# A change to a kernel

A Trainium2 kernel in Tile. Each change is traced through the code before it is run; then its result is given, and at the end why.

## The inputs

From the reference program:

~~~python
D_MODEL = 1024
BATCH = 1
SEQ = 2048
DEPTH = 1
HEAD_DIM = 64
RWKV_HEADS = 8
RWKV_WIDTH = RWKV_HEADS * HEAD_DIM
DECAY_LORA = 32
AAA_LORA = 32
ATTN_HEADS = 8
ATTN_WIDTH = ATTN_HEADS * HEAD_DIM
MIX_WIDTH = RWKV_WIDTH + ATTN_WIDTH
Q_RANK = 256
KV_RANK = 128
IDX_HEADS = 4
IDX_DIM = 64
TOPK_MAX = 256
Q_BLOCK = 128
NORM_EPS = 1e-6
LN_EPS = 1e-5
GN_EPS = 64e-5
SHIFT_SIZES = [RWKV_WIDTH, RWKV_WIDTH, RWKV_WIDTH, DECAY_LORA, AAA_LORA]
SHIFT_COLS = sum(SHIFT_SIZES)
IN_SIZES = [SHIFT_COLS, RWKV_WIDTH, Q_RANK, KV_RANK, IDX_DIM, IDX_HEADS, ATTN_WIDTH]
IN_COLS = sum(IN_SIZES)
SHIFT_SPLITS = np.cumsum(SHIFT_SIZES)[:-1].tolist()
IN_SPLITS = np.cumsum(IN_SIZES)[:-1].tolist()
kernel_name = "hymba_rwkv7_dsa_hybrid"
_drawn_inputs = setup_inputs
def setup_inputs(seed: int = 0) -> dict:
    key = jax.random.key(seed)
    ks = jax.random.split(key, 24)
    L = DEPTH
    f32 = jnp.float32
    nrm = lambda k, shape, scale: scale * jax.random.normal(k, shape, f32)
    gain = lambda k, shape: 1.0 + 0.05 * jax.random.normal(k, shape, f32)
    hd = (L, RWKV_HEADS, HEAD_DIM)
    return {
        "x": nrm(ks[0], (BATCH, SEQ, D_MODEL), 1.0),
        "norm_g": gain(ks[1], (L, D_MODEL)),
        "w_in": nrm(ks[2], (L, D_MODEL, IN_COLS), D_MODEL ** -0.5),
        "mu_shift": jax.random.uniform(ks[3], (L, SHIFT_COLS), f32),
        "w0": jax.random.uniform(ks[4], (L, RWKV_WIDTH), f32, -2.0, 2.0),
        "w_up": nrm(ks[5], (L, DECAY_LORA, RWKV_WIDTH), 0.5 * DECAY_LORA ** -0.5),
        "a0": nrm(ks[6], (L, RWKV_WIDTH), 0.5),
        "a_up": nrm(ks[7], (L, AAA_LORA, RWKV_WIDTH), 0.5 * AAA_LORA ** -0.5),
        "k_k": 0.85 + 0.05 * jax.random.normal(ks[8], hd, f32),
        "k_a": gain(ks[9], hd),
        "r_k": nrm(ks[10], hd, 0.1),
        "gn_g": gain(ks[11], hd),
        "gn_b": nrm(ks[12], hd, 0.02),
        "q_norm_g": gain(ks[13], (L, Q_RANK)),
        "kv_norm_g": gain(ks[14], (L, KV_RANK)),
        "w_uq": nrm(ks[15], (L, Q_RANK, ATTN_WIDTH), Q_RANK ** -0.5),
        "w_uk": nrm(ks[16], (L, ATTN_HEADS, KV_RANK, HEAD_DIM), KV_RANK ** -0.5),
        "w_uv": nrm(ks[17], (L, ATTN_HEADS, KV_RANK, HEAD_DIM), KV_RANK ** -0.5),
        "w_qidx": nrm(ks[18], (L, Q_RANK, IDX_HEADS * IDX_DIM), Q_RANK ** -0.5),
        "kidx_g": gain(ks[19], (L, IDX_DIM)),
        "kidx_b": nrm(ks[20], (L, IDX_DIM), 0.02),
        "w_out": nrm(ks[21], (L, MIX_WIDTH, D_MODEL), MIX_WIDTH ** -0.5),
        "final_g": gain(ks[22], (D_MODEL,)),
    }
def setup_inputs(seed=0):
    import zlib
    import numpy as np
    out = dict(_drawn_inputs(seed))
    spreads = {}
    factors = {'k_k': 200.0,
     'gn_g': 9.408,
     'gn_b': 24.479,
     'q_norm_g': 6.994,
     'kv_norm_g': 8.0,
     'kidx_g': 7.665,
     'kidx_b': 8.0,
     'w_up': 2.828,
     'k_a': 2.845,
     'r_k': 2.78}
    for name, (base, spread) in spreads.items():
        noise = np.random.default_rng([zlib.crc32(name.encode()), seed]).standard_normal(out[name].shape)
        drawn = base * np.exp(spread * noise) if base else spread * noise
        out[name] = __import__('jax').numpy.asarray(drawn.astype(out[name].dtype))
    for name, factor in factors.items():
        out[name] = (out[name] * factor).astype(out[name].dtype)
    return out
~~~

## The kernel

This version passes the check below. Parts that the changes do not touch are left out, as marked.

~~~python
from contextlib import ExitStack, contextmanager
import concourse.bass as bass
import concourse.tile as tile
from concourse import mybir
from concourse._compat import with_exitstack
F32 = mybir.dt.float32
F32R = mybir.dt.float32r
BF16 = mybir.dt.bfloat16
I32 = mybir.dt.int32
U16 = mybir.dt.uint16
F16 = mybir.dt.float16
AF = mybir.ActivationFunctionType
OP = mybir.AluOpType
AX = mybir.AxisListType
PSUM = bass.MemoryType.PSUM
T = 2048
D = 1024
NB = 16
NG = 4
KD = 8
HD = 64
NP = 4
TOPK = 256.0
BIG = 2.0 ** 100
STEPS = 12
LOW = -3.0e38
DEC = 0.6065306597126334
C_R, C_K, C_V, C_WD, C_GR, C_QD, C_KV, C_KI, C_WI, C_GA = (
    0, 512, 1024, 1536, 1600, 2112, 2368, 2496, 2560, 2564)
@with_exitstack
def kernel_body(ctx: ExitStack, tc: tile.TileContext, x, norm_g, w_in, mu_shift, w0, w_up, a0, a_up,
# ... lines 32 to 34 left out
    V, S, G, PE = nc.vector, nc.scalar, nc.gpsimd, nc.tensor
    dma = nc.sync.dma_start
    uid = [0]
    def nm(s):
        uid[0] += 1
        return f"{s}_{uid[0]}"
    consts = ctx.enter_context(tc.tile_pool(name="consts", bufs=1))
    def const(shape, dt, name):
        return consts.tile(shape, dt, name=name, tag=name)
    def dram(shape, dt, name):
        return tc.dram_tile(shape, dt, name=name)
# ... lines 46 to 56 left out
    def on_act(b):
        return b % 2 == 0
# ... lines 59 to 72 left out
    def colvec(ap, n, name):
        t = const([128, n], F32, name)
        dma(t, ap.rearrange("(n p) -> p n", p=128))
        return t
# ... lines 77 to 102 left out
    def rpow(out_ap, in_ap):
        G.tensor_tensor(out_ap, in_ap, mhalf[:in_ap.shape[0], :in_ap.shape[-1]], op=OP.pow)
    def f32(ap):
        return ap.bitcast(F32)
    @contextmanager
    def later():
        old = tc.cur_priority
        tc.cur_priority = old + 1000000
        yield
        tc.cur_priority = old
    def pools(stack, name, side):
        return (stack.enter_context(tc.tile_pool(name=name, bufs=1, side=side, reuse_waits="tile")),
                stack.enter_context(tc.tile_pool(name=name + "p", bufs=1, side=side, space=PSUM, reuse_waits="tile")))
    with ExitStack() as left, ExitStack() as right:
        env = dict(locals())
        with ExitStack() as sl:
            env["ps_"], env["pss"] = pools(sl, "pS", "left")
            with ExitStack() as sr:
                env["pa"], env["ps"] = pools(sr, "pX", "right")
# ... lines 122 to 133 left out
    with tc.tile_pool(name="pB", bufs=1) as pb, tc.tile_pool(name="pBp", bufs=1, space=PSUM) as pbp:
        any_bad = pb.tile([128, 1], F32, name="any_bad", tag="any_bad")
        V.tensor_reduce(any_bad, bad, axis=AX.X, op=OP.max)
        rows = pbp.tile([1, 1], F32, name="rows", tag="rows")
        PE.matmul(rows, any_bad, ones1, start=True, stop=True)
        flag = pb.tile([1, 1], I32, name="flag", tag="flag")
# ... lines 140 to 143 left out
    if dbg:
        for n in dbg:
            v = locals().get(n)
            for i, t in enumerate(v if isinstance(v, list) else [v]):
# ... lines 148 to 151 left out
                o = nc.dram_tensor(f"dbg_{n}_{i}", list(t.shape), t.dtype, kind="ExternalOutput").ap()
                dma(o, t)
class NS:
    def __init__(self, d):
        self.__dict__.update(d)
def picker(e, tls, KI, wi_a, wi_s, fast):
# ... lines 158 to 161 left out
    def setup_s():
# ... lines 163 to 172 left out
        for b in range(2):
            mk = tls([128, T], BF16, "mk", 2)
            if b:
                V.memset(mk[:, 0:128], 0.0)
            V.tensor_scalar(mk[:, b * 128:(b + 1) * 128], cmask, 0.0, -BIG, op0=OP.is_lt, op1=OP.mult)
            dma(e.d_mask[b], mk[:, :(b + 1) * 128])
    def queries(j):
        cq = []
        for i in range(2):
            c = tls([128, 2, 256], F32R, f"cq{i}")
            G.dma_start(c, e.d_cq[i][:, :, j * 256:(j + 1) * 256])
            cq.append(c)
        qh = tls([128, 4, 256], F32R, "qh")
        ql = tls([128, 4, 256], F32R, "ql")
        for hp in range(2):
            pq = e.pss.tile([128, 2, 256], F32, name=nm("lg"), tag="lg", bufs=2)
            for h in range(2):
                for k in range(2):
                    wh = wqh[:, k, 2 * hp + h].rearrange("p a b -> p (a b)")
                    wl = wql[:, k, 2 * hp + h].rearrange("p a b -> p (a b)")
                    PE.matmul(pq[:, h], wh, cq[0][:, k], start=k == 0, stop=False)
                    PE.matmul(pq[:, h], wh, cq[1][:, k], start=False, stop=False)
                    PE.matmul(pq[:, h], wl, cq[0][:, k], start=False, stop=k == 1)
            sl = slice(2 * hp, 2 * hp + 2)
            S.activation(qh[:, sl], pq, AF.Copy)
            V.tensor_tensor(ql[:, sl], pq, f32(qh)[:, sl], op=OP.subtract)
        return qh, ql
    def scores(b, qh, ql):
# ... lines 201 to 203 left out
        for c0 in range(0, n, 512):
            w = min(512, n - c0)
            wp = max(w, 256)
            for h in range(4):
                lg = e.pss.tile([128, 512], F32, name=nm("lg"), tag="lg", bufs=2)
# ... lines 209 to 223 left out
    def setup_fast():
        for i in range(STEPS + 1):
            V.memset(halves[:, i:i + 1], 0.5 ** (i + 1))
        V.memset(powers[:, 0:1], -1.0)
        V.memset(powers[:, 1:3], -2.0 / 3.0)
        for i in range(8):
            V.memset(iota8[:, i:i + 1], i + 1.0)
    def quick(b, xs, on_act):
        n = (b + 1) * 128
        TE = G if on_act else V
        x16 = tls([128, T], F16, "x16", 2)
        mk = tls([128, T], BF16, "mk", 2)
        eq = tls([128, T], BF16, "eq", 1)
        xm = tls([128, T], F32, "xm", 1)
        st = tls([128, 64], F32, "st", 3)
        def col(i, w=1):
            return st[:, i:i + w]
# ... lines 241 to 262 left out
        for i in range(STEPS):
            TE.tensor_scalar(col(24), col(9), col(9), col(9), op0=OP.mult, op1=OP.mult)
            c, thr = col(25), TOPK
            if on_act:
                S.activation(mk[:, :n], x16[:, :n], AF.Sign, bias=col(24), accum_out=c)
                thr = 2 * TOPK - n
            else:
                V.tensor_scalar(mk[:, :n], x16[:, :n], col(24), 0.0, op0=OP.is_ge, op1=OP.add, accum_out=c)
            TE.tensor_scalar(col(26), c, thr, col(10 + i), op0=OP.is_ge, op1=OP.mult)
            if i < STEPS - 1:
# ... lines 273 to 275 left out
        if on_act:
            TE.tensor_scalar(col(24), col(24), -1.0, None, op0=OP.mult)
        V.tensor_scalar(mk[:, :n], x16[:, :n], col(24), 0.0, op0=OP.is_ge, op1=OP.add, accum_out=col(27))
        V.scalar_tensor_tensor(xm[:, :n], mk[:, :n], -BIG, xs[:, :n], op0=OP.mult, op1=OP.add)
        V.max(out=col(32, 8), in_=xm[:, :n])
        G.tensor_scalar(col(28), col(27), -1.0, TOPK, op0=OP.mult, op1=OP.add)
# ... lines 282 to 288 left out
        G.tensor_scalar(col(50), col(48), 0.5, None, op0=OP.is_lt)
        V.tensor_scalar(mk[:, :n], xs[:, :n], th, -BIG, op0=OP.is_lt, op1=OP.mult)
        V.tensor_scalar(eq[:, :n], xs[:, :n], th, -BIG, op0=OP.is_equal, op1=OP.mult)
        V.tensor_tensor_scan(xm[:, :n], eq[:, :n], eq[:, :n], 0.0, OP.add, OP.bypass)
        V.tensor_scalar(e.bad[:, b:b + 1], xm[:, n - 1:n], col(49), col(50), op0=OP.is_gt, op1=OP.max)
        V.scalar_tensor_tensor(eq[:, :n], xm[:, :n], col(49), eq[:, :n], op0=OP.is_lt, op1=OP.mult)
        V.tensor_tensor(mk[:, :n], mk[:, :n], eq[:, :n], op=OP.add)
        dma(e.d_mask[b], mk[:, :n])
    def exact(b, xs, on_act):
        n = (b + 1) * 128
        top = tls([128, T], U16, "top", 2)
        low = tls([128, T], U16, "low", 2)
        mk = tls([128, T], BF16, "mk", 2)
        for c0 in range(0, n, 512):
            w = min(512, n - c0)
# ... lines 304 to 311 left out
        def col(i):
            return st[:, i:i + 1]
        def search(data, cnt0, cand, thr, res):
            V.memset(col(cand), 0.5 - 32768.0 if on_act else 32768.0)
            for i in range(16):
                bit = float(2 ** (15 - i))
                c = col(cnt0 + i)
                if on_act:
                    S.activation(mk[:, :n], data[:, :n], AF.Sign, bias=col(cand), accum_out=c)
                    bit = -bit
                else:
                    V.tensor_scalar(mk[:, :n], data[:, :n], col(cand), 0.0, op0=OP.is_ge, op1=OP.add, accum_out=c)
                (G if on_act else V).tensor_scalar(col(90), c, thr, -bit, op0=OP.is_lt, op1=OP.mult)
                (G if on_act else V).tensor_scalar(col(cand), col(90), col(cand), bit / 2 if i < 15 else 0.0,
# ... lines 326 to 330 left out
        def rejected(cnt0, thr, res):
            c = st[:, cnt0:cnt0 + 16]
            if on_act:
                V.tensor_scalar(c, c, float(n), 0.5, op0=OP.add, op1=OP.mult)
            V.scalar_tensor_tensor(c, c, thr, c, op0=OP.is_lt, op1=OP.mult)
            V.tensor_reduce(col(res), c, axis=AX.X, op=OP.max)
# ... lines 337 to 355 left out
        for i, c0 in enumerate(range(0, n, 512)):
# ... lines 357 to 366 left out
            V.scalar_tensor_tensor(eq[:, :w], pf[:, :w], col(41), eq[:, :w], op0=OP.is_lt, op1=OP.mult)
            V.tensor_tensor(mk[:, c0:c0 + w], lt[:, :w], eq[:, :w], op=OP.add)
        dma(e.d_mask[b], mk[:, :n])
    def choose(js):
        for j in js:
            qh, ql = queries(j)
            for b in (2 * j, 2 * j + 1):
                xs = scores(b, qh, ql)
                with e.later():
                    (quick if fast else exact)(b, xs, e.on_act(b))
                yield
    def setup():
        setup_s()
        if fast:
            setup_fast()
    return setup, choose
def again(env):
    e = NS(env)
    with ExitStack() as st:
        e.ps_, e.pss = e.pools(st, "pS", "left")
        def tls(shape, dt, tag, bufs=1):
            return e.ps_.tile(shape, dt, name=e.nm(tag), tag=tag, bufs=bufs)
        KI = tls([128, T], F32R, "KI")
# ... lines 390 to 402 left out
def phase_as(env):
# ... lines 404 to 407 left out
    def tl(shape, dt, tag, bufs=1):
        return pa.tile(shape, dt, name=nm(tag), tag=tag, bufs=bufs)
    def pst(shape, tag, bufs=1):
        return ps.tile(shape, F32, name=nm(tag), tag=tag, bufs=bufs)
    def t2(dt=F32):
        return tl([128, 512], dt, "t2", 6)
    def tls(shape, dt, tag, bufs=1):
        return e.ps_.tile(shape, dt, name=nm(tag), tag=tag, bufs=bufs)
    gb = tl([128, D], F32, "gb")
    dma(gb, bass.AP(tensor=e.norm_g.tensor, offset=e.norm_g.offset, ap=[[0, 128], [1, D]]))
    KI = tls([128, T], F32R, "KI")
# ... lines 419 to 424 left out
    def lora_weights():
        raw = tl([128, KD, 128], F32, "wraw", 1).rearrange("p a b -> p (a b)").rearrange("p (a b) -> p a b", a=2)
        V.memset(raw, 0.0)
        for s in (0, 64):
            dma(raw[s:s + 32, 0, :], e.w_up[0])
            dma(raw[s + 32:s + 64, 1, :], e.a_up[0])
        S.activation(w2s, raw, AF.Copy)
        V.tensor_tensor(w2s[64:128], raw[64:128], f32(w2s)[64:128], op=OP.subtract)
    def load_w(cols, pad=False):
        raw = tl([128, KD, 128], F32, "wraw", 1)
        src = e.w_in[0].rearrange("(k p) c -> p k c", p=128)
        if pad:
            G.memset(raw, 0.0)
        for t0, s0, w in cols:
            dma(raw[:, :, t0:t0 + w], src[:, :, s0:s0 + w])
        wh = tl([128, KD, 128], F32R, "wh", 3)
        wl = tl([128, KD, 128], F32R, "wl", 3)
        S.activation(wh, raw, AF.Copy)
        V.tensor_tensor(wl, raw, f32(wh), op=OP.subtract)
        return wh, wl
    XH, XL = {}, {}
    def x_group(g):
# ... lines 447 to 449 left out
        for tb in range(4 * g, 4 * g + 4):
# ... lines 451 to 458 left out
            for hf in range(2):
                pt = pst([128, 4, 128], "tr", 2)
                for k in range(4):
                    kk = hf * 4 + k
# ... lines 463 to 469 left out
    def x_again(g):
        XH[g] = tl([128, KD, 512], F32R, "xh", 2)
        XL[g] = tl([128, KD, 512], F32R, "xl", 2)
        G.dma_start(XH[g], e.d_x[g - 2][0])
        G.dma_start(XL[g], e.d_x[g - 2][1])
    def proj(w, g):
        wh, wl = w
        pm = pst([128, 512], "pm", 3)
        for k in range(KD):
            PE.matmul(pm, wh[:, k], XH[g][:, k], start=k == 0, stop=False)
            PE.matmul(pm, wh[:, k], XL[g][:, k], start=False, stop=False)
            PE.matmul(pm, wl[:, k], XH[g][:, k], start=False, stop=k == KD - 1)
        return pm
    def shift(pm, blk, mu, om):
        m1 = tl([128, 513], F32, "m1", 1)
        G.tensor_copy(m1[:, 0:1], carry[:, blk:blk + 1])
        S.activation(m1[:, 1:513], pm, AF.Copy, scale=mu)
        xs = t2()
        V.scalar_tensor_tensor(xs, pm, om, m1[:, 0:512], op0=OP.mult, op1=OP.add)
        G.tensor_copy(carry[:, blk:blk + 1], m1[:, 512:513])
        return xs
# ... lines 491 to 506 left out
    def row_spread(rs, ncol):
        pb = pst([128, 512], "tr", 2)
        w = 128 // ncol
        if ncol == 2:
            rx = t2()
            V.tensor_copy(rx.rearrange("p (a b) -> p a b", b=w), rs[:, :8, None].to_broadcast([128, 8, w]))
        for tb in range(4):
            src = rs[:, tb:tb + 1].to_broadcast([128, 128]) if ncol == 1 else rx[:, tb * 128:tb * 128 + 128]
            PE.transpose(pb[:, tb * 128:(tb + 1) * 128], src, ident)
        return pb
    def split_store(t, dst, sl):
        h = t2(F32R)
        l = t2(F32R)
        S.activation(h, t, AF.Copy)
        V.tensor_tensor(l, t, f32(h), op=OP.subtract)
        dma(dst[0][sl], f32(h))
        dma(dst[1][sl], f32(l))
    def index_proj(g, ws):
        t = t2()
        S.activation(t[0:68], proj(ws[0], g)[0:68], AF.Copy)
        qr, sqs = [], []
        for j in range(2):
            pm = proj(ws[1 + j], g)
            qr.append(t2())
            S.activation(qr[j], pm, AF.Copy)
        return t, qr
    def index_group(g, t, qr):
        sqs = []
        for j in range(2):
            sqs.append(t2())
            S.activation(sqs[j], qr[j], AF.Square)
        rsq = row_rsqrt(sqs, 1, 1.0 / 256, 1e-6)
        pt = pst([128, 4, 64], "tr", 2)
        for k in range(4):
            PE.transpose(pt[:, k], t[0:64, k * 128:(k + 1) * 128], ident[0:64, 0:64])
# ... lines 542 to 551 left out
        for k in range(4):
            V.tensor_scalar(kn[:, k], pt[:, k][:, None, :].to_broadcast([128, 2, 64]),
                            mv[:, k, 0:1], rs[:, k:k + 1], op0=OP.subtract, op1=OP.mult)
        pk = pst([128, 512], "tr", 2)
        for k in range(4):
            PE.transpose(pk[:, k * 128:(k + 1) * 128], kn[:, k].rearrange("p a b -> p (a b)"), ident)
# ... lines 558 to 571 left out
    def lora(pm, g):
# ... lines 573 to 579 left out
        def part(p, which, bias, dst):
            def finish():
                pl = pst([128, 512], "tr", 2)
                sl = slice(p * 128, p * 128 + 128)
                PE.matmul(pl, w2s[:, which, sl], wh, start=True, stop=False)
                PE.matmul(pl, w2s[:, which, sl], wl, start=False, stop=True)
                at = t2()
                S.activation(at, pl, AF.Sigmoid, bias=bias[:, p:p + 1])
                dma(dst[p][:, g * 512:g * 512 + 512], at)
            return finish
        return [part(p, *x) for p in range(NP) for x in ((1, e.a0c, e.d_a), (0, e.w0c, e.d_sw))]
    def latent(pm, g):
# ... lines 592 to 596 left out
        def finish():
            pb = row_spread(rs, 1)
            V.scalar_tensor_tensor(t, t, e.kvgc, pb, op0=OP.mult, op1=OP.mult)
            split_store(t, e.d_ckT, (slice(None), slice(g * 512, g * 512 + 512)))
            pt = pst([128, 4, 128], "tr", 2)
            for k in range(4):
                PE.transpose(pt[:, k], t[:, k * 128:(k + 1) * 128], ident)
# ... lines 604 to 619 left out
            def finish():
                pb = row_spread(rs, 2)
                kk = t2()
                V.scalar_tensor_tensor(kk, ks, e.kkc[:, p:p + 1], pb, op0=OP.mult, op1=OP.mult)
                dma(e.d_kk[p][:, gsl], kk)
            return finish
        return job
    def shifted(p, blk, dst):
        def job(pm, g):
            xs = shift(pm, blk + p, e.mu_r[:, blk + p:blk + p + 1], e.om_r[:, blk + p:blk + p + 1])
            dma(dst[p][:, g * 512:g * 512 + 512], xs)
        return job
    def gate(p, dst):
        def job(pm, g):
            sg = t2()
            S.activation(sg, pm, AF.Silu)
            dma(dst[p][:, g * 512:g * 512 + 512], sg)
        return job
    jobs = dict(kv=([(0, C_KV, 128)], latent), lora=([(0, C_WD, 64), (64, C_WD, 64)], lora))
    for p in range(NP):
        c = p * 128
        jobs.update({f"r{p}": ([(0, C_R + c, 128)], shifted(p, 0, e.d_r)), f"gr{p}": ([(0, C_GR + c, 128)], gate(p, e.d_gr)),
                     f"k{p}": ([(0, C_K + c, 128)], keys(p)), f"v{p}": ([(0, C_V + c, 128)], shifted(p, 8, e.d_v)),
                     f"ga{p}": ([(0, C_GA + c, 128)], gate(p, e.d_ga))})
    def visit(gs, rounds, nxt=()):
        late = []
        for i, names in enumerate(rounds):
            some = [(load_w(jobs[n][0]), jobs[n][1]) for n in names.split()]
            for gi, g in enumerate(gs):
                for w, job in some:
                    pm = proj(w, g)
                    for _ in range(2):
                        if late:
                            late.pop(0)()
                    f = job(pm, g)
                    if f:
                        late += f if isinstance(f, list) else [f]
                if i == len(rounds) - 1:
                    while late:
                        late.pop(0)()
                    if nxt:
                        x_again(nxt[gi])
            yield
    def index_weights():
        ws = [load_w([(0, C_KI, 64), (64, C_WI, 4)], pad=True)]
        if not hasattr(e, "kig"):
            e.__dict__.update(e.vectors())
            env.update(e.__dict__)
        return ws + [load_w([(0, C_QD + j * 128, 128)]) for j in range(2)]
    def mix(*gens):
        while next(gens[0], gens) is not gens:
            for x in gens[1:]:
                next(x, None)
    order = (2, 3, 0, 1)
    x_group(2)
    ws = index_weights()
    for i, g in enumerate(order):
        t, qr = index_proj(g, ws)
        if i < 3:
            x_group(order[i + 1])
        index_group(g, t, qr)
    lora_weights()
    dma(e.d_ki, f32(KI))
    dma(e.d_wi, wi)
    setup_s()
    shares = choose(range(7, 0, -1))
    for _ in range(2):
        next(shares)
    mix(visit((0, 1), ["r0 gr0 k0", "lora v0 ga0", "kv r1", "gr1 k1", "v1 ga1", "r2 gr2", "k2 v2", "ga2 r3", "gr3 k3",
                       "v3 ga3"], (2, 3)), shares)
    mix(visit((2, 3), ["r0 gr0 k0", "lora v0 ga0", "kv r1", "gr1 k1", "v1 ga1", "r2 gr2", "k2 v2", "ga2 r3", "gr3 k3",
                       "v3 ga3"]), shares)
    for _ in shares:
        pass
def phase_r(env):
    e = NS(env)
    nc, tc, pa, ps, dma, V, S, G, PE, f32, rpow, nm, ident = (
        e.nc, e.tc, e.pr, e.psr, e.dma, e.V, e.S, e.G, e.PE, e.f32, e.rpow, e.nm, e.ident)
    C = 64
    NC = 4
    W = 2 * C
    NU = 2 * NC
    HALF = (slice(0, 64), slice(64, 128))
    def tl(shape, dt, tag, bufs=1):
        return pa.tile(shape, dt, name=nm(tag), tag=tag, bufs=bufs)
    def pst(shape, tag, bufs=1):
        return ps.tile(shape, F32, name=nm(tag), tag=tag, bufs=bufs)
    restart = tl([128, NC, C], F32, "restart")
    V.memset(restart, 1.0)
    V.memset(restart[:, :, 0:1], 0.0)
    mask = tl([128, 2, 2, C], F32, "mask")
    V.memset(mask, 1.0)
    for i in range(2):
        V.memset(mask[HALF[i], i, 0], -1.0)
        for hs in HALF:
            for m, op in ((0, OP.is_gt), (1, OP.is_ge)):
                G.affine_select(mask[hs, i, m], mask[hs, i, m], pattern=[[1, C]], base=0, channel_multiplier=-1,
                                compare_op=op, fill=0.0)
    hsum = tl([128, 2, 64], F32, "hsum")
    V.memset(hsum, 0.0)
    for h in range(2):
        V.memset(hsum[HALF[h], h], 1.0)
    SB = {}
    step = [0] * NP
    for p in range(NP):
        for i in range(2):
            SB[p, i] = tl([128, 2, 64], F32, f"S{p}{i}")
            G.memset(SB[p, i], 0.0)
    fl = lambda t: t.rearrange("p a b -> p (a b)")
    def prep(tq, i):
        sl = slice(tq * W, tq * W + W)
        u = NS(dict(ps=(i, 2 + i), sl=sl, i=i))
        ld = tl([128, 5, NC, C], F32, "ld", 2)
        u.vt = tl([128, 2, C + W], F32, "vt", 2)
        for g, p in enumerate(u.ps):
            dma(ld[:, :, 2 * g:2 * g + 2].rearrange("p i a b -> p i (a b)"), e.d_rw[p][:, :, sl])
            if tq:
                dma(u.vt[:, g], e.d_v[p][:, tq * W - C:tq * W + W])
            else:
                dma(u.vt[:, g, C:], e.d_v[p][:, sl])
        if not tq:
            G.memset(u.vt[:, :, 0:C], 0.0)
        sw, kk, a, r, k = (ld[:, n] for n in range(5))
        u.r = r
        half = [slice(2 * g, 2 * g + 2) for g in range(2)]
        L = tl([128, NC, C], F32, "L")
        V.tensor_tensor_scan(fl(L), fl(restart), fl(sw), 0.0, OP.mult, OP.add)
        eL = tl([128, NC, C + 1], F32, "eL")
        G.memset(eL[:, :, 0:1], 1.0)
        S.activation(eL[:, :, 1:], L, AF.Exp, scale=-DEC)
        S.activation(L, L, AF.Exp, scale=DEC)
        u.eC = tl([128, NC], F32, "eC", 4)
        G.tensor_copy(u.eC, eL[:, :, C])
        u.X = tl([128, NC, 2, C], F32, "X", 4)
        u.BK = tl([128, NC, 2, C], F32, "BK", 2)
        bp, kp = u.BK[:, :, i], u.BK[:, :, 1 - i]
        G.tensor_tensor(bp, kk, a, op=OP.mult)
        for p, hf in zip(u.ps, half):
            V.tensor_scalar(a[:, hf], a[:, hf], e.kac[:, p:p + 1], e.oka[:, p:p + 1], op0=OP.mult, op1=OP.add)
        V.tensor_tensor(k, k, a, op=OP.mult)
        V.tensor_tensor(kp, k, L, op=OP.mult)
        G.tensor_tensor(bp, bp, L, op=OP.mult)
        V.tensor_tensor(u.X[:, :, 0], kk, eL[:, :, 0:C], op=OP.mult)
        V.tensor_tensor(u.X[:, :, 1], r, eL[:, :, 1:], op=OP.mult)
        u.E = tl([128, 2, NC, 2 * C], F32, "E", 4)
        mk = mask[:, i].rearrange("p a b -> p (a b)")[:, None, :].to_broadcast([128, NC, 2 * C])
        for h in range(2):
            pe = pst([128, NC, 2 * C], "rp", 1)
            for c in range(NC):
                PE.matmul(pe[:, c], u.BK[HALF[h], c].rearrange("p a b -> p (a b)"),
                          u.X[HALF[h], c].rearrange("p a b -> p (a b)"), start=True, stop=True)
            V.tensor_tensor(u.E[:, h], pe, mk, op=OP.mult)
        for p, hf in zip(u.ps, half):
            V.scalar_tensor_tensor(r[:, hf], r[:, hf], e.rkc[:, p:p + 1], k[:, hf], op0=OP.mult, op1=OP.mult)
        return u
    def prep2(u):
        pb = pst([128, 2, W], "rp", 1)
        PE.matmul(fl(pb), fl(hsum), fl(u.r), start=True, stop=True)
        u.bv = tl([128, 2, W], F32, "bv", 4)
        V.tensor_tensor(u.bv, pb, u.vt[:, :, C:], op=OP.mult)
        u.BT = tl([128, NC, 128], F32, "BT", 4)
        u.SV = tl([128, NC, 128], F32, "SV", 4)
        G.memset(u.SV[HALF[u.i]], 0.0)
        pt = pst([128, NC, 128], "rp", 1)
        for c in range(NC):
            PE.transpose(pt[:, c], u.BK[:, c].rearrange("p a b -> p (a b)"), ident)
        S.activation(u.BT, pt, AF.Copy)
        pt = pst([128, NC, 128], "rp", 1)
        for c in range(NC):
            g, o = divmod(c, 2)
            if u.i:
                PE.transpose(pt[0:64, c], u.vt[:, g, (o + 1) * C:(o + 2) * C], ident)
            else:
                PE.transpose(pt[:, c], u.vt[:, g, o * C:o * C + 128], ident)
        hs = HALF[1 - u.i]
        S.activation(u.SV[hs], pt[hs], AF.Copy)
    def inverse(us):
        du = e.dram([2, 2, NU, 32, 32], F32, nm("du"))
        dx = e.dram([2, 2, NU, 32, 32], F32, nm("dx"))
        A = tl([128, 32, 32], F32, "A")
        for i, u in enumerate(us):
            for k in range(2):
                ps_ = slice(64 * i + k * 32, 64 * i + k * 32 + 32)
                dma(du[k, i].rearrange("u s t -> s u t"),
                    u.E[ps_, :, :, k * 32:k * 32 + 32].rearrange("s h c t -> s (h c) t"))
        for j in range(4):
            dma(A[32 * j:32 * j + 32], du.rearrange("k i u s t -> (k i u) s t"))
        Xr = tl([128, 8, 32], F32, "Xr")
        G.memset(Xr, 0.0)
        for j in range(4):
            G.memset(Xr.rearrange("p i t -> p (i t)")[32 * j:32 * j + 32, j:256:36], 1.0)
        tmp = tl([128, 8, 32], F32, "Xtmp")
        for s in range(31):
            m, w = s // 4 + 1, 31 - s
            G.tensor_tensor(tmp[:, :m, :w], Xr[:, :m, s:s + 1].to_broadcast([128, m, w]),
                            A[:, s:s + 1, s + 1:].to_broadcast([128, m, w]), op=OP.mult)
            G.tensor_tensor(Xr[:, :m, s + 1:], Xr[:, :m, s + 1:], tmp[:, :m, :w], op=OP.add)
        dv = dx.rearrange("k i u (r j) t -> j (k i u) r t", j=4)
        for j in range(4):
            dma(dv[j], Xr[32 * j:32 * j + 32])
        TT = tl([128, NU, 64], F32, "TT", 2)
        for i in range(2):
            G.memset(TT[64 * i + 32:64 * i + 64, :, 0:32], 0.0)
            for k in range(2):
                dma(TT[64 * i + 32 * k:64 * i + 32 * k + 32, :, k * 32:k * 32 + 32],
                    dx[k, i].rearrange("u s t -> s u t"))
        return TT
    def merge(us, TT):
        XT = tl([128, NU, 32], F32, "XT")
        pm = tl([128, NU, 32], F32, "pm")
        pp = pst([128, NU, 32], "ch0", 1)
        q = [slice(32 * n, 32 * n + 32) for n in range(4)]
        for i, u in enumerate(us):
            V.transpose(XT[q[2 * i]], TT[q[2 * i], :, 0:32])
            for v in range(NU):
                PE.matmul(pp[q[2 * i + 1], v], u.E[q[2 * i], v // NC, v % NC, 32:64], XT[q[2 * i], v],
                          start=True, stop=True)
            S.activation(pm[q[2 * i + 1]], pp[q[2 * i + 1]], AF.Copy)
        pq = pst([128, NU, 32], "ch1", 1)
        for i, u in enumerate(us):
            for v in range(NU):
                PE.matmul(pq[q[2 * i], v], pm[q[2 * i + 1], v], TT[q[2 * i + 1], v, 32:64], start=True, stop=True)
            S.activation(TT[q[2 * i], :, 32:64], pq[q[2 * i]], AF.Copy)
    def chain(us, TT, y, g, o):
        c = 2 * g + o
        ch = f"ch{g}"
        S0, S1 = [], []
        for u in us:
            p = u.ps[g]
            S0.append(SB[p, step[p] % 2])
            step[p] += 1
            S1.append(SB[p, step[p] % 2])
        flat = lambda t: t.rearrange("p a b -> p (a b)")
        def read(plane, tag):
            pr = pst([128, 128], tag, 1)
            for i, u in enumerate(us):
                for h in range(2):
                    PE.matmul(pr[HALF[i], HALF[h]], u.E[:, h, c, plane * C:plane * C + C], u.SV[:, c, HALF[h]],
                              start=h == 0, stop=False, skip_group_check=True)
                PE.matmul(pr[HALF[i]], u.X[:, c, plane], flat(S0[i]), start=False, stop=True, skip_group_check=True)
            return pr
        R = tl([128, 128], F32, "R", 2)
        V.tensor_copy(R, read(0, ch))
        pz = pst([128, 128], ch, 1)
        SP = []
        for i, u in enumerate(us):
            SP.append(tl([128, 2, 64], F32, "SP", 4))
            S.activation(SP[i], S0[i], AF.Copy, scale=u.eC[:, c:c + 1])
            for h in range(2):
                PE.matmul(pz[HALF[i], HALF[h]], TT[HALF[i], h * NC + c], R[HALF[i], HALF[h]], start=True, stop=True)
            S.activation(u.SV[HALF[i], c], pz[HALF[i]], AF.Copy, scale=-1.0)
        pS = pst([128, 2, 64], ch, 1)
        for i, u in enumerate(us):
            for h in range(2):
                PE.matmul(pS[HALF[h], i], u.BT[:, c, HALF[h]], u.SV[:, c, HALF[h]], start=True, stop=True)
            for h in range(2):
                hs = HALF[h]
                V.scalar_tensor_tensor(S1[i][hs, h], pS[hs, i], u.eC[hs, c:c + 1], SP[i][hs, h],
                                       op0=OP.mult, op1=OP.add)
        S.activation(y[:, c], read(1, "py"), AF.Copy)
    def tail(us, y):
        yv = y.rearrange("t c (h i) -> t (c h) i", h=2)
        st = tl([128, 3, NU], F32, "gst", 2)
        V.tensor_reduce(st[:, 0], yv, axis=AX.X, op=OP.add)
        V.tensor_scalar(st[:, 0], st[:, 0], 1.0 / 64, None, op0=OP.mult)
        bc = lambda a: a[:, :, None].to_broadcast([128, NU, 64])
        V.tensor_tensor(yv, yv, bc(st[:, 0]), op=OP.subtract)
        sq = tl([128, NU, 64], F32, "ysq")
        S.activation(sq, yv, AF.Square)
        V.tensor_reduce(st[:, 1], sq, axis=AX.X, op=OP.add)
        V.tensor_scalar(st[:, 1], st[:, 1], 1.0 / 64, 64e-5, op0=OP.mult, op1=OP.add)
        rpow(st[:, 2], st[:, 1])
        V.tensor_tensor(yv, yv, bc(st[:, 2]), op=OP.mult)
        pt = pst([128, NC, 2, C], "py", 1)
        for c in range(NC):
            PE.transpose(pt[:, c].rearrange("p a b -> p (a b)"), y[:, c], ident)
        for i, u in enumerate(us):
            yo = tl([128, 2, W], F32, "yo", 1)
            gr = tl([128, 2, W], F32, "gr")
            for g, p in enumerate(u.ps):
                dma(gr[:, g], e.d_gr[p][:, u.sl])
                S.activation(yo[:, g].rearrange("p (a b) -> p a b", a=2), pt[:, 2 * g:2 * g + 2, i], AF.Identity,
                             scale=e.gng[:, p:p + 1], bias=e.gnb[:, p:p + 1])
            G.tensor_tensor(yo, yo, u.bv, op=OP.add)
            G.tensor_tensor(yo, yo, gr, op=OP.mult)
            for g, p in enumerate(u.ps):
                dma(e.d_y[p][:, u.sl], yo[:, g])
    def prepare(n):
        us = [prep(n, i) for i in range(2)]
        TT = inverse(us)
        for u in us:
            prep2(u)
        return us, TT
    N = T // W
    nxt = prepare(0)
    for n in range(N):
        us, TT = nxt
        merge(us, TT)
        if n + 1 < N:
            nxt = prepare(n + 1)
        y = tl([128, NC, 128], F32, "y", 2)
        for o in range(2):
            for g in range(2):
                chain(us, TT, y, g, o)
        with e.later():
            tail(us, y)
def phase_t(env):
    e = NS(env)
    nc, tc, pa, ps, dma, V, S, G, PE, f32, rpow, nm, ident = (
        e.nc, e.tc, e.pa, e.ps, e.dma, e.V, e.S, e.G, e.PE, e.f32, e.rpow, e.nm, e.ident)
    QB = 2
    W = QB * 128
    def tl(shape, dt, tag, bufs=1):
        return pa.tile(shape, dt, name=nm(tag), tag=tag, bufs=bufs)
    def pst(shape, tag, bufs=1):
        return ps.tile(shape, F32, name=nm(tag), tag=tag, bufs=bufs)
    ckT = [tl([128, T], F32R, f"ckT{i}") for i in range(2)]
    ck = [tl([128, NB, 128], F32R, f"ck{i}") for i in range(2)]
    for i in range(2):
        G.dma_start(ckT[i], e.d_ckT[i])
        G.dma_start(ck[i], e.d_ck[i])
    tr = lambda: tl([128, 512], F32, "sc", 10)
    wuk = tr().rearrange("p (h d) -> p h d", h=8)
    dma(wuk, e.w_uk[0].rearrange("h r d -> r h d"))
    wuq = [tr() for k in range(2)]
    for k in range(2):
        dma(wuq[k], e.w_uq[0, k * 128:k * 128 + 128, :])
    wuv = tr().rearrange("p (h d) -> p h d", h=8)
    dma(wuv, e.w_uv[0].rearrange("h r d -> r h d"))
    ukT = tr().rearrange("p (a b) -> p a b", a=NP)
    uqT = [tr().rearrange("p (a b) -> p a b", a=NP) for k in range(2)]
    pt = pst([128, 4, 128], "tr", 2)
    for p in range(NP):
        PE.transpose(pt[:, p], wuk[:, 2 * p:2 * p + 2].rearrange("p a b -> p (a b)"), ident)
    S.activation(ukT, pt, AF.Copy, scale=0.125)
    for k in range(2):
        pt = pst([128, 4, 128], "tr", 2)
        for p in range(NP):
            PE.transpose(pt[:, p], wuq[k][:, p * 128:p * 128 + 128], ident)
        S.activation(uqT[k], pt, AF.Copy)
    wch = tl([128, 2, 8, 128], F32R, "wch")
    wcl = tl([128, 2, 8, 128], F32R, "wcl")
    for k in range(2):
        for h in range(2):
            hs = slice(h * 64, h * 64 + 64)
            pt = pst([128, 4, 128], "tr", 2)
            for p in range(NP):
                PE.matmul(pt[:, p], uqT[k][hs, p], ukT[hs, p], start=True, stop=True)
            S.activation(wch[:, k, h::2], pt, AF.Copy)
            V.tensor_tensor(wcl[:, k, h::2], pt, f32(wch)[:, k, h::2], op=OP.subtract)
    uvh = tl([128, NP, 3, 64], F32R, "uvh")
    uvl = tl([128, NP, 3, 64], F32R, "uvl")
    for h in range(2):
        S.activation(uvh[:, :, 2 * h], wuv[:, h::2], AF.Copy)
        V.tensor_tensor(uvl[:, :, 2 * h], wuv[:, h::2], f32(uvh)[:, :, 2 * h], op=OP.subtract)
    for u in (uvh, uvl):
        V.memset(f32(u)[:, :, 1], 0.0)
    sel0 = tr()[0:4, 0:256].rearrange("p (c a b) -> p c a b", c=2, a=2)
    V.memset(sel0, 1.0)
    G.affine_select(sel0, sel0, pattern=[[2, 2], [1, 2], [0, 64]], base=0, channel_multiplier=-1,
                    compare_op=OP.is_equal, fill=0.0)
    sel = tl([4, 128], F32R, "sel")
    V.tensor_tensor(sel.rearrange("p (a b) -> p a b", a=2), sel0[:, 0], sel0[:, 1], op=OP.add)
    cqs, mks = {}, {}
    def group(g):
        gsl = slice(g * W, g * W + W)
        cqs[g] = []
        for i in range(2):
            c = tl([128, 2, W], F32R, f"cq{i}", 1)
            G.dma_start(c, e.d_cq[i][:, :, gsl])
            cqs[g].append(c)
    def mask_in(g):
        for qb in range(QB * g, QB * g + QB):
            mks[qb] = tl([128, T], BF16, "mk", 3)
            dma(mks[qb][:, :(qb + 1) * 128], e.d_mask[qb])
    def onto(g, p):
        if p == 0:
            group(g)
        cq = cqs[g]
        qh = tl([128, 2, W], F32R, "qh", 2)
        ql = tl([128, 2, W], F32R, "ql", 2)
        pq = pst([128, 2, W], "om", 1)
        for h in range(2):
            for k in range(2):
                PE.matmul(pq[:, h], wch[:, k, 2 * p + h], cq[0][:, k], start=k == 0, stop=False)
                PE.matmul(pq[:, h], wch[:, k, 2 * p + h], cq[1][:, k], start=False, stop=False)
                PE.matmul(pq[:, h], wcl[:, k, 2 * p + h], cq[0][:, k], start=False, stop=k == 1)
        S.activation(qh, pq, AF.Copy)
        V.tensor_tensor(ql, pq, f32(qh), op=OP.subtract)
        return qh, ql
    def attend(g, p, qh, ql):
        gsl = slice(g * W, g * W + W)
        oh = tl([128, 2, W], F32R, "oh", 1)
        ol = tl([128, 2, W], F32R, "ol", 1)
        sums = tl([128, QB, 2], F32, "sums", 2)
        rs = tl([128, QB, 2, 2], F32R, "rs", 2)
        sums4 = tl([128, QB, 2, 4], F32, "sums4", 2)
        for q in range(QB):
            qb = QB * g + q
            n = (qb + 1) * 128
            qs = slice(q * 128, q * 128 + 128)
            PR = []
            for h in range(2):
                parts = []
                mx = tl([128, 8], F32, "mx", 4)
                for nt, c0 in enumerate(range(0, n, 512)):
                    w = min(512, n - c0)
                    wp = max(w, 256)
                    pS = pst([128, 512], "s", 1)
                    PE.matmul(pS[:, :wp], qh[:, h, qs], ckT[0][:, c0:c0 + wp], start=True, stop=False)
                    PE.matmul(pS[:, :wp], qh[:, h, qs], ckT[1][:, c0:c0 + wp], start=False, stop=False)
                    PE.matmul(pS[:, :wp], ql[:, h, qs], ckT[0][:, c0:c0 + wp], start=False, stop=True)
                    sc = tl([128, 512], F32, "sc", 10)
                    V.tensor_tensor_reduce(out=sc[:, :w], in0=pS[:, :w], in1=mks[qb][:, c0:c0 + w],
                                           scale=1.0, scalar=LOW, op0=OP.add, op1=OP.max,
                                           accum_out=mx[:, nt:nt + 1])
                    parts.append((sc, w))
                nt = len(parts)
                V.tensor_reduce(mx[:, 4:5], mx[:, :nt], axis=AX.X, op=OP.max, negate=True)
                for i, (sc, w) in enumerate(parts):
                    S.activation(sc[:, :w], sc[:, :w], AF.Exp, bias=mx[:, 4:5], accum_out=sums4[:, q, h, i:i + 1])
                V.tensor_reduce(sums[:, q, h:h + 1], sums4[:, q, h, :nt], axis=AX.X, op=OP.add)
                PR.append(parts)
            po = pst([128, 2, 128], "om", 1)
            for kb in range(0, qb + 1, 2):
                m = min(2, qb + 1 - kb)
                pt = pst([128, 2, 2, 128], "tr", 2)
                for i in range(m):
                    for h in range(2):
                        PE.transpose(pt[:, i, h], PR[h][(kb + i) // 4][0][:, (kb + i) % 4 * 128:(kb + i) % 4 * 128 + 128], ident)
                th = tl([128, 2, 2, 128], F32R, "pth", 2)
                tw = tl([128, 2, 2, 128], F32R, "ptl", 2)
                S.activation(th[:, :m], pt[:, :m], AF.Copy)
                V.tensor_tensor(tw[:, :m], pt[:, :m], f32(th)[:, :m], op=OP.subtract)
                pof = po.rearrange("p a b -> p (a b)")
                for i in range(m):
                    rh = th[:, i].rearrange("p a b -> p (a b)")
                    PE.matmul(pof, ck[0][:, kb + i], rh, start=kb + i == 0, stop=False)
                    PE.matmul(pof, ck[1][:, kb + i], rh, start=False, stop=False)
                for i in range(m):
                    rl = tw[:, i].rearrange("p a b -> p (a b)")
                    PE.matmul(pof, ck[0][:, kb + i], rl, start=False, stop=kb + i == qb)
            S.activation(oh[:, :, qs], po, AF.Copy)
            V.tensor_tensor(ol[:, :, qs], po, f32(oh)[:, :, qs], op=OP.subtract)
        V.reciprocal(sums, sums)
        S.activation(rs[:, :, 0], sums, AF.Copy)
        V.tensor_tensor(rs[:, :, 1], sums, f32(rs)[:, :, 0], op=OP.subtract)
        pf = pst([128, 2, W], "om", 1)
        rsT, pb, pv = pf[0:4, 1], pf[:, 0], pf[:, 1]
        for q in range(QB):
            PE.transpose(rsT[:, q * 128:q * 128 + 128], f32(rs)[:, q].rearrange("p a b -> p (a b)"), ident)
        rh = tl([4, W], F32R, "rh", 1)
        S.activation(rh, rsT, AF.Copy)
        PE.matmul(pb, sel, rh, start=True, stop=True)
        ga = tl([128, W], F32, "ga", 1)
        dma(ga, e.d_ga[p][:, gsl])
        V.tensor_tensor(ga, ga, pb, op=OP.mult)
        for h in range(2):
            uh = uvh[:, p, h:h + 2].rearrange("p a b -> p (a b)")
            ul = uvl[:, p, h:h + 2].rearrange("p a b -> p (a b)")
            PE.matmul(pv, uh, oh[:, h], start=h == 0, stop=False)
            PE.matmul(pv, uh, ol[:, h], start=False, stop=False)
            PE.matmul(pv, ul, oh[:, h], start=False, stop=h == 1)
        V.tensor_tensor(ga, ga, pv, op=OP.mult)
        dma(e.d_y[4 + p][:, gsl], ga)
    items = [(g, p) for g in range(T // W) for p in range(NP)]
    nxt = onto(*items[0])
    for i, (g, p) in enumerate(items):
        if p == 0:
            mask_in(g)
        cur = nxt
        if i + 1 < len(items):
            nxt = onto(*items[i + 1])
        attend(g, p, *cur)
def phase_w(env):
    e = NS(env)
    nc, tc, pa, ps, dma, V, S, G, PE, f32, rpow, nm, ident = (
        e.nc, e.tc, e.pa, e.ps, e.dma, e.V, e.S, e.G, e.PE, e.f32, e.rpow, e.nm, e.ident)
    def tl(shape, dt, tag, bufs=1):
        return pa.tile(shape, dt, name=nm(tag), tag=tag, bufs=bufs)
    def pst(shape, tag, bufs=1):
        return ps.tile(shape, F32, name=nm(tag), tag=tag, bufs=bufs)
    fg = tl([128, D], F32, "fg")
    dma(fg, bass.AP(tensor=e.final_g.tensor, offset=e.final_g.offset, ap=[[0, 128], [1, D]]))
    wh = tl([128, 8, D], F32R, "wh")
    wl = tl([128, 8, D], F32R, "wl")
    src = e.w_out[0].rearrange("(m p) d -> p m d", p=128)
    for m in range(8):
        raw = tl([128, D], F32, "yh", 2).bitcast(F32)
        dma(raw, src[:, m])
        S.activation(wh[:, m], raw, AF.Copy)
        V.tensor_tensor(wl[:, m], raw, f32(wh)[:, m], op=OP.subtract)
    for tb in range(NB):
        ts = slice(tb * 128, tb * 128 + 128)
        yr = tl([128, 8, 128], F32, "yr", 1)
        for m in range(8):
            dma(yr[:, m], e.d_y[m][:, ts])
        yh = tl([128, 8, 128], F32R, "yh", 2)
        yl = tl([128, 8, 128], F32R, "yl", 2)
        S.activation(yh, yr, AF.Copy)
        V.tensor_tensor(yl, yr, f32(yh), op=OP.subtract)
        xr = tl([128, D], F32, "xr", 1)
        dma(xr, e.x[0, ts, :])
        for hf in range(2):
            ds = slice(hf * 512, hf * 512 + 512)
            po = pst([128, 512], "po", 3)
            for m in range(8):
                PE.matmul(po, yh[:, m], wh[:, m, ds], start=m == 0, stop=False)
                PE.matmul(po, yh[:, m], wl[:, m, ds], start=False, stop=False)
            for m in range(8):
                PE.matmul(po, yl[:, m], wh[:, m, ds], start=False, stop=m == 7)
            V.tensor_tensor(xr[:, ds], po, xr[:, ds], op=OP.add)
        st = tl([128, 4], F32, "st", 3)
        S.activation(yl.rearrange("p a b -> p (a b)"), xr, AF.Square, accum_out=st[:, 0:1])
        V.tensor_scalar(st[:, 1:2], st[:, 0:1], 1.0 / D, 1e-6, op0=OP.mult, op1=OP.add)
        rpow(st[:, 2:3], st[:, 1:2])
        V.scalar_tensor_tensor(xr, xr, st[:, 2:3], fg, op0=OP.mult, op1=OP.mult)
        dma(e.out[0, ts, :], xr)
_INS = ['x', 'norm_g', 'w_in', 'mu_shift', 'w0', 'w_up', 'a0', 'a_up', 'k_k', 'k_a', 'r_k', 'gn_g', 'gn_b',
        'q_norm_g', 'kv_norm_g', 'w_uq', 'w_uk', 'w_uv', 'w_qidx', 'kidx_g', 'kidx_b', 'w_out', 'final_g']
_OUTS = [((1, 2048, 1024), 'float32')]
def kernel(**inputs):
# ... lines 1142 to 1148 left out
    for name in _INS:
        a = _np.ascontiguousarray(inputs[name])
        arrays[f"in_{name}_dram"] = a
        args.append(nc.dram_tensor(f"in_{name}_dram", a.shape, _mybir.dt.from_np(a.dtype), kind="ExternalInput").ap())
    for i, (shape, dtype) in enumerate(_OUTS):
        dt = _mybir.dt.from_np(_np.dtype(dtype))
        args.append(nc.dram_tensor(f"out_{i}_dram", shape, dt, kind="ExternalOutput").ap())
# ... lines 1156 to 1160 left out
~~~

## The check

Each version is built for the chip and then run in the instruction-level simulator with its race detector on. The run must end, and the outputs must be finite and agree with the reference within bounds. A version can fail by a data race, a semaphore race, a deadlock, NaN or inf, wrong values, a read of memory that it has not written, or a refusal by the build. The simulator fills memory that was never written with NaN and refuses most reads of bytes that still belong to an earlier tile. Tile gives a tile its slot at its first write; tiles of one tag take their slots in the order in which the code first writes them, while other ready work may be reordered; a deadlock over slots is found when the kernel is built.

## Change 1, to the kernel above

~~~diff
--- before.py
+++ after.py
@@ -748,9 +748,9 @@
         G.memset(eL[:, :, 0:1], 1.0)
         S.activation(eL[:, :, 1:], L, AF.Exp, scale=-DEC)
         S.activation(L, L, AF.Exp, scale=DEC)
-        u.eC = tl([128, NC], F32, "eC", 4)
+        u.eC = tl([128, NC], F32, "eC", 6)
         G.tensor_copy(u.eC, eL[:, :, C])
-        u.X = tl([128, NC, 2, C], F32, "X", 4)
+        u.X = tl([128, NC, 2, C], F32, "X", 6)
         u.BK = tl([128, NC, 2, C], F32, "BK", 2)
         bp, kp = u.BK[:, :, i], u.BK[:, :, 1 - i]
         G.tensor_tensor(bp, kk, a, op=OP.mult)
@@ -761,7 +761,7 @@
         G.tensor_tensor(bp, bp, L, op=OP.mult)
         V.tensor_tensor(u.X[:, :, 0], kk, eL[:, :, 0:C], op=OP.mult)
         V.tensor_tensor(u.X[:, :, 1], r, eL[:, :, 1:], op=OP.mult)
-        u.E = tl([128, 2, NC, 2 * C], F32, "E", 4)
+        u.E = tl([128, 2, NC, 2 * C], F32, "E", 6)
         mk = mask[:, i].rearrange("p a b -> p (a b)")[:, None, :].to_broadcast([128, NC, 2 * C])
         for h in range(2):
             pe = pst([128, NC, 2 * C], "rp", 1)
@@ -904,25 +904,29 @@
             G.tensor_tensor(yo, yo, gr, op=OP.mult)
             for g, p in enumerate(u.ps):
                 dma(e.d_y[p][:, u.sl], yo[:, g])
+    N = T // W
+    us, TT = [], []
     def prepare(n):
-        us = [prep(n, i) for i in range(2)]
-        TT = inverse(us)
-        for u in us:
+        us.append([prep(n, i) for i in range(2)])
+        TT.append(inverse(us[n]))
+    def prepare2(n):
+        for u in us[n]:
             prep2(u)
-        return us, TT
-    N = T // W
-    nxt = prepare(0)
+    prepare(0)
+    prepare2(0)
+    prepare(1)
     for n in range(N):
-        us, TT = nxt
-        merge(us, TT)
+        merge(us[n], TT[n])
         if n + 1 < N:
-            nxt = prepare(n + 1)
+            prepare2(n + 1)
+        if n + 2 < N:
+            prepare(n + 2)
         y = tl([128, NC, 128], F32, "y", 2)
         for o in range(2):
             for g in range(2):
-                chain(us, TT, y, g, o)
+                chain(us[n], TT[n], y, g, o)
         with e.later():
-            tail(us, y)
+            tail(us[n], y)
 def phase_t(env):
     e = NS(env)
     nc, tc, pa, ps, dma, V, S, G, PE, f32, rpow, nm, ident = (
@@ -938,7 +942,7 @@
     for i in range(2):
         G.dma_start(ckT[i], e.d_ckT[i])
         G.dma_start(ck[i], e.d_ck[i])
-    tr = lambda: tl([128, 512], F32, "sc", 10)
+    tr = lambda: tl([128, 512], F32, "sc", 8)
     wuk = tr().rearrange("p (h d) -> p h d", h=8)
     dma(wuk, e.w_uk[0].rearrange("h r d -> r h d"))
     wuq = [tr() for k in range(2)]
@@ -990,7 +994,7 @@
             cqs[g].append(c)
     def mask_in(g):
         for qb in range(QB * g, QB * g + QB):
-            mks[qb] = tl([128, T], BF16, "mk", 3)
+            mks[qb] = tl([128, T], BF16, "mk", 2)
             dma(mks[qb][:, :(qb + 1) * 128], e.d_mask[qb])
     def onto(g, p):
         if p == 0:
@@ -1029,7 +1033,7 @@
                     PE.matmul(pS[:, :wp], qh[:, h, qs], ckT[0][:, c0:c0 + wp], start=True, stop=False)
                     PE.matmul(pS[:, :wp], qh[:, h, qs], ckT[1][:, c0:c0 + wp], start=False, stop=False)
                     PE.matmul(pS[:, :wp], ql[:, h, qs], ckT[0][:, c0:c0 + wp], start=False, stop=True)
-                    sc = tl([128, 512], F32, "sc", 10)
+                    sc = tl([128, 512], F32, "sc", 8)
                     V.tensor_tensor_reduce(out=sc[:, :w], in0=pS[:, :w], in1=mks[qb][:, c0:c0 + w],
                                            scale=1.0, scalar=LOW, op0=OP.add, op1=OP.max,
                                            accum_out=mx[:, nt:nt + 1])
~~~

### Trace

1. Hunks in order.
- `prep`: tags `eC`, `X` and `E` go from 4 to 6 slots in the phase_r pool.
- Driver: `prepare` is split. It now does `prep` and `inverse`, while `prepare2` does `prep2`. `us` and `TT` become lists, and `prepare` runs two steps ahead. Tags met: `ld`, `vt`, `BK`, `TT`, `BT`, `SV`, `bv`, and PSUM `rp`.
- phase_t: `sc` goes from 10 to 8 in both places, and `mk` from 3 to 2.

2. Names and indices. `us.append(...)` and `TT.append(inverse(us[n]))` run for n = 0 and 1 before the loop, then for 2 at trip 0. At trip 7 the call is `prepare2(8)` then `prepare(9)`. With N = 16, trip 13 calls `prepare(15)`, trip 14 calls only `prepare2(15)`, and trip 15 calls neither. Every `us[n]` exists before `merge(us[n], TT[n])`. `merge`, `chain`, `tail` and `inverse` take `us` as a parameter, so the lists do not shadow anything.

3. `ld`, `vt`, `BK` with 2 slots: is `prep(n+2)` overwriting data that `prep2(n+1)` still needs? `prep2` reads `u.r` (a view of `ld`), `u.vt` and `u.BK`. At trip 0 `prepare2(1)` is written before `prepare(2)`, and before the loop `prepare2(0)` precedes `prepare(1)`. The two slots of step n+1 are therefore released by accesses earlier in the code. The in-place writes to `a`, `k` and `r` stay inside `prep`, and `r` becomes the product that `hsum` sums. This closes.

4. `X`, `E`, `eC` with 6 slots. At `prepare(2)` in trip 0, steps 0 and 1 are live for `chain`, holding four slots; step 2 takes the fifth and sixth. At trip 1, `prepare(3)` takes the slots of step 0, whose last reader `chain(us[0], ...)` is earlier in the code. Six is enough.

5. `BT`, `SV`, `bv` with 4 slots. `prepare2(1)` at trip 0 takes the third and fourth. `prepare2(2)` at trip 1 needs those of step 0, released by `chain` of step 0 and, for `bv`, by `tail` of step 0. Both are written earlier. `tail` has delayed priority but depends on nothing from `prepare2(2)`, so no cycle forms.

6. `TT` with 2 slots: can `inverse` of step 2 deadlock? `TT = tl([128, NU, 64], F32, "TT", 2)` for step 2 is first written by `G.memset(TT[64 * i + 32:...` inside `prepare(2)`, while `TT[0]` is still to be read by `chain(us[0], TT[0], ...)`, which comes later in the code. The memset must wait for that chain. The chain's own needs are `E[0]`, `X[0]`, `SV[0]`, `BT[0]`, `eC[0]`, the `SB` state, and tags `R`, `SP`, `y`, `ch0`, `ch1`, `py`. None is first written by `prepare(2)`, whose tags are `ld`, `vt`, `L`, `eL`, `eC`, `X`, `BK`, `E`, `rp`, `A`, `Xr`, `Xtmp`, `TT`. The chain issues on PE, V and S only, so a held G instruction does not stop it. Ready work may be reordered, so the chain runs and releases `TT[0]`. The lookahead is shortened, but no cycle is shown.

7. `du` and `dx` are fresh DRAM tiles per call through `nm`, so running steps 1 and 2 closer together shares no DRAM. `A`, `Xr` and `Xtmp` have one slot each and are used only inside one `inverse` in code order.

8. `sc` with 8 slots. For qb = 15, n = 2048, giving four parts per head and two heads in `PR`: eight live tiles, all needed until `PE.transpose(pt[:, i, h], PR[h]...`. Eight slots fit exactly. At setup `tr()` is called for wuk, two wuq, wuv, ukT, two uqT and `sel0`: also eight. No cycle.

9. `mk` with 2 slots. `mask_in(g)` takes two tiles, and those of g-1 are last read by `attend(g - 1, 3, ...)`, written earlier. The third slot was prefetch only. This closes.

10. PSUM is unchanged. phase_r has `rp`, `ch0`, `ch1`, `py` at one bank each; phase_t has `tr` 2, `om` 1, `s` 1. That is eight banks together, which fits the two phases being resident at once. The opening of `pr` is in left-out lines, but the trimming of phase_t for phase_r's growth also points to a shared budget.

11. Space in bytes per partition. Growth: `X` 2 × 2048, `E` 2 × 4096, `eC` 2 × 32 = 12352. Savings: `sc` 2 × 2048 and `mk` 4096 = 8192. The net is +4160. Does it fit?
- phase_r after: constants and `S` 6656, `ld` 10240, `vt` 3072, `L` 1024, `eL` 1056, `eC` 192, `X` 12288, `BK` 4096, `E` 24576, `bv` 4096, `BT` 8192, `SV` 8192, `A` 4096, `Xr` and `Xtmp` 2048, `TT` 4096, `XT` and `pm` 2048, `R` 1024, `SP` 2048, `y` 4096, `gst` 192, `ysq` 2048, `yo` and `gr` 2048. Sum 107424.
- phase_t after: `ckT` 16384, `ck` 16384, `sc` 16384, `wch` and `wcl` 16384, `uvh` and `uvl` 6144, `sel` 512, `cq` 4096, `mk` 8192, `qh` and `ql` 8192, `oh` and `ol` 4096, `sums`, `rs`, `sums4`, `mx` 384, `pth` and `ptl` 8192, `rh` and `ga` 2048. Sum 107392.
- Together 214816, before the `consts` pool, which holds column vectors and perhaps `ident`.

12. The limit. The Trainium skill (SBUF) gives 224 KiB active per partition less 16 KiB of descriptor scratch, about 208 KiB = 212992. Before the change the two pools took 210656, leaving 2336 for `consts`; a few small column vectors and an identity of 512 bytes plausibly fit there, so the passing version agrees with this limit. After the change the pools alone exceed it by 1824. Reclaiming 8192 does not pay for 12352.

13. Weighing. Data order, slot counts and names close; the `TT` wait is the riskiest scheduling point and closes on the chain needing nothing from `prepare(2)`. The byte total exceeds the budget if both pools are resident, which the eight-bank PSUM split supports. The residual doubt is the left-out pool opening and the approximate limit. The forecast is a refusal for lack of SBUF when the kernel is built.

Verdict before the run: the build refuses it (chance of passing: 30 in 100).

### Result

The version was refused by the build.

~~~text
ValueError: Not enough space for pool "pT" with 104.875 kb per partition, max_allocated=0 in MemoryType.SB. There was 101.6875 kb per partition left
  Pool allocated at kernel.py:114
  line 1161, in kernel: kernel_body(tc, *args)
~~~

## Trying a fix

Steps 11 and 12 found this fault. Step 11's 107392 bytes are the message's 104.875 kb for "pT"; 101.6875 kb, 104128 bytes, was left, so a repair must supply 3264 bytes. Single `pth` and `ptl` slots free 4096 without shrinking the lookahead's tags.

~~~diff
--- before.py
+++ after.py
@@ -1052,6 +1052,6 @@
                     for h in range(2):
                         PE.transpose(pt[:, i, h], PR[h][(kb + i) // 4][0][:, (kb + i) % 4 * 128:(kb + i) % 4 * 128 + 128], ident)
-                th = tl([128, 2, 2, 128], F32R, "pth", 2)
-                tw = tl([128, 2, 2, 128], F32R, "ptl", 2)
+                th = tl([128, 2, 2, 128], F32R, "pth", 1)
+                tw = tl([128, 2, 2, 128], F32R, "ptl", 1)
                 S.activation(th[:, :m], pt[:, :m], AF.Copy)
                 V.tensor_tensor(tw[:, :m], pt[:, :m], f32(th)[:, :m], op=OP.subtract)
~~~

The pool "pT" shrinks to 103296 bytes, 100.875 kb, and leaves 832 bytes. Each `th` and `tw` is last read by the matmuls of its own `kb` pass, before the next pass writes either tile, so one slot closes no cycle. The new risk is a fault that the space refusal hid, above all the wait of `TT` in `prepare(2)` for the later `chain`; nothing in that chain needs a tile first written there, so a pass is likely. Chance of passing: 84 in 100.

The patched version passed the check.

The run confirms that 4096 bytes make "pT" fit and that the build finds no deadlock in the two-step lookahead; the patched version was not run on a chip. The patch cures the fault for the check and keeps change 1 whole. It gives up the overlap of one `kb` pass with the next on `pth` and `ptl`. No run tested the two single slots apart, and no other place needs mending.

## Why change 1 failed

The rule that the build applies is that a pool needs its whole size free in each partition beside the pools that stay resident.

Before the change the lines were protected by a narrow margin: with 12352 bytes fewer in phase_r, 116480 bytes were free for a phase_t pool of 115584, so 896 were spare. The change's net growth of 4160 overran that margin.

On a chip. The build refuses this version, so no program exists and nothing reaches a chip.

The trace in hindsight. The forecast was right. Step 11 decided it: its phase_t sum is exact, and its net growth of 4160 less the old margin of 896 gives the missing 3264. Step 12 guessed that "a few small column vectors and an identity of 512 bytes plausibly fit there"; the `consts` size is not printed, and step 13 called the limit approximate. Recounted, the phase_r sum of 107424 plus the 104128 left is 211552, which leaves 1440 bytes below 212992 for all else, if that limit holds. The result settles step 13's doubt about shared residence. Step 6's claim that the `TT` wait forms no cycle, left open by the refusal, is borne out by the patched version, which keeps the two-step lookahead and passes.

To carry over. When a change adds slots in one pool and pays for them by cutting another that is resident beside it, add both sides in bytes per partition with padding: here 12352 added against 8192 returned overran a margin of 896.
